# A change to a kernel

A Trainium2 kernel in raw Bass. Each change is traced through the code before it is run; then its result is given, and at the end why.

## The inputs

From the reference program:

~~~python
D_MODEL = 1024
BATCH = 1
SEQ = 1024
DEPTH = 1
RWKV_HEAD = 64
D_RWKV = D_MODEL // 2
N_RWKV_HEADS = D_RWKV // RWKV_HEAD
DECAY_LORA = 64
AAA_LORA = 64
GATE_LORA = 160
LN_X_EPS = 64e-5
D_CONV = D_MODEL // 2
CONV_WIDTH = 3
N_MEM = 256
N_XHEADS = 4
XHEAD_DIM = D_MODEL // N_XHEADS
D_FF = 4 * D_MODEL
RMS_EPS = 1e-6
SPLITS = (D_RWKV, D_RWKV, D_RWKV, DECAY_LORA, AAA_LORA, GATE_LORA,
          D_CONV, D_CONV, D_CONV,
          D_MODEL, D_MODEL)
D_IN = sum(SPLITS)
RWKV_COLS = 3 * D_RWKV + DECAY_LORA + AAA_LORA + GATE_LORA
CHUNK = 64
SB_BLOCK = 128
EPS = 1e-6
DN_HEADS = 4
DN_DK = 128
DN_DV = 128
DN_CONV = 4
SB_HEADS = 8
SB_DH = 64
DN_WIDTH = DN_HEADS * DN_DV
SB_WIDTH = SB_HEADS * SB_DH
N_BRANCH = 2
A_QKV1 = 2 * DN_HEADS * DN_DK + DN_WIDTH
A_Z1 = A_QKV1 + DN_WIDTH
A_B1 = A_Z1 + DN_HEADS
A_A1 = A_B1 + DN_HEADS
B_QKV1 = A_A1 + 3 * SB_WIDTH
B_Z1 = B_QKV1 + SB_WIDTH
G1 = B_Z1 + N_BRANCH * D_MODEL
PROJ_WIDTH = G1
_drawn_inputs = setup_inputs
def setup_inputs(seed=0):
    out = dict(first_inputs(seed))
    for name, value in second_inputs(seed + 1).items():
        if name != "x":
            out[name + "_2"] = value
    return out
def setup_inputs(seed=0):
    import zlib
    import numpy as np
    out = dict(_drawn_inputs(seed))
    spreads = {}
    factors = {'b_gate': 8.0,
     'w_lora_w': 8.0,
     'a0': 5.452,
     'k_k': 3.851,
     'k_a': 3.616,
     'ln_x_w': 3.795,
     'ln_x_b': 8.0,
     'norm_xattn': 8.0,
     'norm_mem': 6.83,
     'norm_gain_2': 4.627,
     'b_gate_2': 8.0,
     'dn_out_gain_2': 8.0,
     'sb_q_gain_2': 8.0,
     'sb_k_gain_2': 8.0}
    for name, (base, spread) in spreads.items():
        noise = np.random.default_rng([zlib.crc32(name.encode()), seed]).standard_normal(out[name].shape)
        drawn = base * np.exp(spread * noise) if base else spread * noise
        out[name] = __import__('jax').numpy.asarray(drawn.astype(out[name].dtype))
    for name, factor in factors.items():
        out[name] = (out[name] * factor).astype(out[name].dtype)
    return out
~~~

## The kernel

This version passes the check below. Parts that the changes do not touch are left out, as marked.

~~~python
from contextlib import ExitStack
import concourse.bass as bass
from concourse import mybir
F32 = mybir.dt.float32
F32R = mybir.dt.float32r
ALU = mybir.AluOpType
ACT = mybir.ActivationFunctionType
AX_X = mybir.AxisListType.X
P = 128
SEQ = 1024
HALF = 512
D = 1024
KT = D // P
# ... lines 14 to 30 left out
def wait(eng, sem, value):
    if not (isinstance(value, int) and value <= 0):
        eng.wait_ge(sem, value)
def apart(c, eng):
    eng.sem_inc(c.passed, 1)
class Steps:
    def __init__(self, sem):
        self.sem, self.total, self.shift = sem, 0, 0
    def mark(self, ins):
        ins.then_inc(self.sem, 1)
        self.total += 1
        return self.total + self.shift
    def wait(self, eng, value=None):
        wait(eng, self.sem, self.total + self.shift if value is None else value)
# ... lines 45 to 56 left out
def first(i):
# ... lines 58 to 60 left out
class Weights:
# ... lines 62 to 65 left out
        self.slots = 3 if self.per % 3 == 0 else 2
# ... lines 67 to 81 left out
        c, s, src = self.core, self.slot(u), self.sources[u](i)
# ... lines 83 to 135 left out
    def multiply_early(self, pe, parts, hi, lo, before, banks=None):
# ... lines 137 to 174 left out
    def subtract(self, eng, beside=None):
# ... lines 176 to 185 left out
    def ready(self, pe, i, u):
        pe.wait_ge(self.core.w_split, self.t0 + i * self.per + (u + 1))
    def done(self, eng, i, u):
        eng.wait_ge(self.core.tile_done, self.t0 + i * self.per + (u + 1))
    def multiply(self, pe, u, out, hi, lo, kts=range(KT), offset=0, width=HALF, before=None, half=0):
# ... lines 191 to 201 left out
class LateNorm:
    def __init__(self, c, name, weights, dst, gain=None):
        self.c, self.name, self.weights, self.dst = c, name, weights, dst
        self.gain = (lambda k: vec(c, gain, k)) if gain else (lambda k: c.both_gains[:, k:k + 1])
# ... lines 206 to 209 left out
        self.rounded, self.split, self.squared, self.added = (self.c.sem(f"{self.name}_{n}")
                                                              for n in ("rounded", "split", "squared", "added"))
        self.totalled, self.summed, self.made = (self.c.sem(f"{self.name}_{n}") for n in ("totalled", "summed", "made"))
    def round(self, act, k):
        c = self.c
        act.activation(self.dst[0][:, k], c.x[:, k], ACT.Copy, scale=self.gain(k)).then_inc(self.rounded, 1)
# ... lines 216 to 222 left out
    def dve_rest(self, dve, k):
        c = self.c
        hi, lo = self.dst
# ... lines 226 to 240 left out
    def act_root(self, act):
        act.wait_ge(self.summed, 1)
        act.activation(self.factor[:], self.c.ps[:, 4:6].rearrange("p b n -> p (b n)"), ACT.Sqrt, bias=self.c.eps[:, 0:1],
                       scale=1.0 / D).then_inc(self.made, 1)
# ... lines 245 to 285 left out
    def sem(name):
        c.stage_sems.append(ctx.enter_context(nc.semaphore(name)))
        return c.stage_sems[-1]
    c.sem = sem
    c.x = sb("x_t", [P, KT, SEQ])
    c.h_base = (nc.sbuf_base + 31) // 32 * 32
    c.h_hi = sb("h_hi", [P, KT, SEQ], F32R)
    c.h_lo = sb("h_lo", [P, KT, SEQ], F32R)
    c.w_raw = sb("w_raw", [P, 3, KT, P])
    c.w_base = (nc.sbuf_base + 31) // 32 * 32
# ... lines 296 to 312 left out
    c.ps = ctx.enter_context(nc.psum_tensor("ps", [P, 8, HALF], F32))
# ... lines 314 to 327 left out
def at(c, off, name, shape, dt=F32):
    return c.nc.alloc_sbuf_tensor_at(name, shape, dt, offset=(c.aux_base + 31) // 32 * 32 + off)
def at_h(c, off, name, shape, dt=F32):
    return c.nc.alloc_sbuf_tensor_at(name, shape, dt, offset=c.h_base + off)
# ... lines 332 to 339 left out
def add_product(c, name, weights, src, late=None):
# ... lines 341 to 393 left out
def tile_of(src, first=0):
    view = src.rearrange("(k p) n -> p k n", p=P)
    return lambda i, step=1, off=0: view[:, :, bass.ds(i * (step * P) + (first + off * P), P)]
class LastProjection:
    def __init__(self, c, w, merged):
        self.c, self.w, self.merged = c, w, merged
        raw = c.w_raw[:].rearrange("p s k n -> p s (k n)")
        self.raw = [raw[:, s] for s in range(2)]
        flat = [buf[:].rearrange("p s k n -> p s (k n)") for buf in (c.w_hi, c.w_lo)]
        self.hi, self.lo = ([part[:, k] for k in range(2)] for part in flat)
# ... lines 404 to 408 left out
        self.rounded, self.split, self.done, self.taken = (c.sem(f"last_{n}") for n in ("rounded", "split", "done", "taken"))
        self.stored, self.x_in = ([c.sem(f"last_{n}{t}") for t in range(TILES)] for n in ("stored", "x_in"))
    def fetch(self, sp, k):
        wait(sp, self.split, k - 1)
        sp.dma_start(self.raw[k % 2], self.w[k * P:(k + 1) * P, :]).then_inc(self.loaded[k % 2], 16)
# ... lines 414 to 416 left out
    def split_row(self, pool, k):
        c = self.c
        pool.wait_ge(self.loaded[k % 2], 16 * (k // 2 + 1))
        pool.tensor_tensor(self.hi[k], self.raw[k % 2], c.ones[:, 0:1].broadcast_to([P, D]), ALU.mult).then_inc(self.rounded, 1)
        pool.wait_ge(self.rounded, k + 1)
        pool.tensor_tensor(self.lo[k], self.raw[k % 2], self.hi[k].bitcast(F32), ALU.subtract).then_inc(self.split, 1)
# ... lines 423 to 430 left out
        cut = slice(half * HALF, (half + 1) * HALF)
# ... lines 432 to 443 left out
    def run(self, out):
        c = self.c
        with c.nc.Block() as block:
# ... lines 447 to 473 left out
            def _(pe):
                for k in range(2, KT):
                    pe.wait_ge(self.split, k + 1)
                    for t in range(TILES):
                        last = self.products(pe, 0, k, t)
                        if k == KT - 1:
                            last.then_inc(self.done, 1)
                for t in range(TILES):
# ... lines 482 to 484 left out
                    last.then_inc(self.done, 1)
            @block.vector
            def _(dve):
                for n in range(2 * TILES):
                    t = n % TILES
                    dve.wait_ge(self.done, n + 1)
                    dve.wait_ge(self.x_in[t], 16 * (n // TILES + 1))
                    dve.tensor_tensor(self.out[t][:], self.out[t][:], c.ps[:, t], ALU.add).then_inc(self.taken, 1)
# ... lines 493 to 503 stand in the diff
        self.down = d["w_down"][0].rearrange("(k p) n -> p k n", p=P)
# ... lines 505 to 552 stand in the diff
            sp.wait_ge(self.pooled, self.released(unit - RAW))
        into, sem = c.w_raw[:, unit % RAW], self.loaded[unit % RAW]
        if unit < KT:
            sp.dma_start(into, self.xo(unit)).then_inc(sem, 16)
            return
        g, m = divmod(unit - KT, 8)
        if m < 4:
            sp.dma_start(into, self.up(4 * g + m)).then_inc(sem, 16)
        else:
            part = self.down[:, HK * g:HK * (g + 1), 2 * P * (m - 4):2 * P * (m - 3)]
            sp.dma_start(into.rearrange("p k n -> p (k n)").rearrange("p (k n) -> p k n", k=HK), part).then_inc(sem, 16)
    def load_first(self, sp):
        for unit in range(RAW):
# ... lines 566 to 624 stand in the diff
                before(k)
            for w, a in ((w_hi, hi), (w_hi, lo), (w_lo, hi)):
                last = pe.matmul(out, w[:, k], a(k), start=start and k == 0 and w is w_hi and a is hi,
# ... lines 628 to 637 stand in the diff
                if before:
                    before(at_k)
                for w, a in ((w_hi, hi), (w_hi, lo), (w_lo, hi)):
                    for h, bank in enumerate(banks):
                        last = pe.matmul(ps[:, bank], w[:, j], a[:, at_k, h * HALF:(h + 1) * HALF],
                                         start=at_k == 0 and w is w_hi and a is hi, stop=at_k == KT - 1 and w is w_lo)
            last.then_inc(self.used, 1)
    def multiply_early(self, pe, parts, hi, lo, before, banks=None):
        self.plain_tile(pe, 0, range(2), hi, lo, before)
class MlpNorm(LateNorm):
    def __init__(self, c, aux):
        self.c, self.name = c, "norm_mlp"
        self.gain = lambda k: vec(c, "norm_mlp", k)
        self.factor = c.nc.alloc_sbuf_tensor_at("norm_mlp_factor", [P, SEQ], F32, offset=c.w_base + 4096 * RING)
# ... lines 652 to 654 left out
        self.squared, self.added, self.totalled = (c.sem(f"norm_mlp_{n}") for n in ("squared", "added", "totalled"))
        self.columned, self.inverted, self.spread, self.kept = (
            c.sem(f"norm_mlp_{n}") for n in ("columned", "inverted", "spread", "kept"))
        self.bank = 7
# ... lines 659 to 665 left out
    def dve_invert(self, dve):
        dve.wait_ge(self.columned, 1)
        dve.tensor_scalar(self.columns[:], self.c.ps[:, self.bank, 0:2 * TILES], 1.0 / D, EPS, ALU.mult, ALU.add).then_inc(self.inverted, 1)
        dve.wait_ge(self.inverted, 1)
        dve.reciprocal(self.columns[:], self.columns[:]).then_inc(self.inverted, 1)
    def pe_spread(self, pe, h):
# ... lines 672 to 674 left out
        for t in range(4):
            one = self.columns[:, 2 * (4 * h + t):2 * (4 * h + t) + 1].broadcast_to([P, P])
            last = pe.matmul(c.ps[:, self.bank, t * P:(t + 1) * P], one, c.ident[:], start=True, stop=True, skip_group_check=True)
        last.then_inc(self.spread, 1)
    def act_keep(self, act, h):
        act.wait_ge(self.spread, h + 1)
        act.copy(self.factor[:, h * HALF:(h + 1) * HALF], self.c.ps[:, self.bank]).then_inc(self.kept, 1)
def xo_mlp(c, s, src, late):
    nc, ps = c.nc, c.ps
    br_hi, br_lo = src
# ... lines 685 to 711 stand in the diff
    late.weights.begin()
    with nc.Block() as block:
        @block.sync
        def _(sp):
            for unit in range(RAW, s.units):
                s.fetch(sp, unit)
            for u in range(2):
                sp.wait_ge(s.pooled, s.released(s.units - RAW + u))
                late.weights.fetch(sp, u, 0)
        @block.gpsimd
        def _(pool):
# ... lines 723 to 732 stand in the diff
            late.weights.ahead = 2
        @block.tensor
        def _(pe):
# ... lines 736 to 778 stand in the diff
                        if k == HK - 1:
                            last.then_inc(s.used if place else half_done, 1)
            def down(g, n):
                o = s.down_op(g, n)
                for place, h in enumerate(down_halves(n)):
                    wait(pe, down_free, 16 * g + 2 * n + place - 2)
# ... lines 785 to 900 stand in the diff
                        act.wait_ge(down_free, 16 * g + 2 * n + 2)
                        late.act(act, n)
        @block.vector
        def _(dve):
# ... lines 905 to 1021 stand in the diff
                            dve.wait_ge(s.used, s.down_op(g, n) + 1)
                        else:
                            dve.wait_ge(half_done, 8 * g + n + 1)
                        dve.tensor_tensor(c.x[:, n, half[h]], c.x[:, n, half[h]], ps[:, bank_of(g, n, place)], ALU.add).then_inc(down_free, 1)
# ... lines 1026 to 1037 left out
DECAY = -0.6065306597126334
STORED = ["a_t", "r_t", "k_t", "b_t", "v_t", "bonus_t", "gate_t"]
class LoraTail:
    def __init__(self, c, weights):
        self.c, self.weights = c, weights
    def act_copy(self, act, plain, mu):
        c = self.c
        self.weights.done(act, 0, 2)
        act.copy(plain[:, 0:1], c.eps[:, 3:4]).then_inc(self.copied, 1)
        act.activation(plain[:, 1:SEQ + 1], c.ps[:, 4:6].rearrange("p b n -> p (b n)"), ACT.Copy, scale=mu).then_inc(self.copied, 1)
    def act_sigmoid(self, act, plain):
        act.wait_ge(self.mixed, 1)
        act.activation(self.c.gate_in2[0:32, :], plain[0:32, 0:SEQ], ACT.Sigmoid).then_inc(self.made, 1)
    def dve(self, dve, plain, rest):
        c = self.c
        dve.wait_ge(self.copied, 2)
        dve.scalar_tensor_tensor(out=plain[:, 0:SEQ], in0=c.ps[:, 4:6].rearrange("p b n -> p (b n)"), scalar=rest,
                                 in1=plain[:, 0:SEQ], op0=ALU.mult, op1=ALU.add).then_inc(self.mixed, 1)
def rwkv_features(c):
# ... lines 1057 to 1063 left out
    def buf(name, width=SEQ):
# ... lines 1065 to 1068 left out
    plain = [buf(f"plain_{n}", SEQ + 1) for n in "krv"]
    k, r, v_b = (p[:, 0:SEQ] for p in plain)
    log_w, a_gate, gate, kk, kf, b_b, rk, l_b, e_neg = (
        buf(n) for n in ("log_w", "a_gate", "gate", "kk", "kf", "b", "rk", "l", "e_neg"))
# ... lines 1073 to 1076 left out
    rest = buf("rest", 16)
# ... lines 1078 to 1090 left out
    src = dict(zip(STORED, (kk[:], r, kf[:], b_b[:], v_b, bonus[:], gate[:])))
# ... lines 1092 to 1094 left out
    def build(scan_in, tail):
        weights.begin()
        with nc.Block() as block:
            @block.sync
            def _(sp):
                def store(i, n, sem, count):
                    sp.wait_ge(sem, count)
# ... lines 1102 to 1187 left out
            def _(act):
# ... lines 1189 to 1202 left out
                def copy(i, n):
                    weights.done(act, i, n)
                    if n:
                        wait(act, stored[("r_t", "v_t")[n - 1]], 16 * i)
                    act.copy(plain[n][:, 0:1], c.eps[:, 3:4]).then_inc(copied, 1)
                    act.activation(plain[n][:, 1:SEQ + 1], both(2 * n), ACT.Copy,
                                   scale=vec(c, "mu_shift", i + order[n])).then_inc(copied, 1)
# ... lines 1210 to 1321 left out
        for n, src in enumerate((c.ident, c.upper, c.upper_eq)):
# ... lines 1323 to 1350 left out
def inverse_pe(pe, n, products, masks, i, dve_events, banks, n_t, t, start="tt0"):
    pe.wait_ge(masks, nth(dve_events, start if n == 1 else f"tt{n - 1}", i))
    for h in range(4):
        cut = slice(h * P, (h + 1) * P)
# ... lines 1355 to 1359 left out
        cut = slice(h * P, (h + 1) * P)
# ... lines 1361 to 1372 left out
    for bank, buf, which in ((banks[1], t, 0), (banks[2], t_t, 1)):
# ... lines 1374 to 1385 left out
def numbered(order):
    count = {}
# ... lines 1388 to 1394 left out
        self.src = [c.scratch[f"rwkv_{n}"].rearrange("a p n -> p a n") for n in STORED[:5]]
# ... lines 1396 to 1415 left out
    def wait(self, eng, i):
        eng.wait_ge(self.loaded[i % 2], 64 * (i // 2 + (1 if i % 2 else 2)))
def rwkv_scan(c, following, first_in):
    nc = c.nc
    ps = c.ps
    base = first_in.size
    def buf(name, shape, at_weights=False):
# ... lines 1423 to 1460 left out
    src = first_in.src
    loads = 12
    def product(eng, name, i):
        if i >= 0:
            eng.wait_ge(products, pe_count[name, i])
# ... lines 1466 to 1468 left out
    def copy(eng, name, i):
        if i >= 0:
            eng.wait_ge(copied, act_count[name, i])
# ... lines 1472 to 1482 left out
    with nc.Block() as block:
# ... lines 1484 to 1528 left out
        def _(pool):
# ... lines 1530 to 1533 left out
            def scale(i, n):
# ... lines 1535 to 1737 left out
        def _(act):
            act.activation(factor[:], c.lend[:].rearrange("p c (n two) -> p two c n", two=2), ACT.Exp,
                           scale=DECAY).then_inc(factored, 1)
# ... lines 1741 to 1864 left out
BRANCH = KT * SEQ * 4
def place(buf, i, h):
    return buf[:, bass.ds(i, 1), h * HALF:(h + 1) * HALF].rearrange("p a n -> p (a n)")
# ... lines 1868 to 1876 left out
        self.src = [c.scratch[f"rwkv_{n}"] for n in ("y", "bonus_t", "gate_t")]
# ... lines 1878 to 1880 left out
        cut = slice(h * HALF, (h + 1) * HALF)
# ... lines 1882 to 1885 left out
        cut = slice(h * HALF, (h + 1) * HALF)
# ... lines 1887 to 1935 left out
        self.src = [c.scratch[f"second_{n}"] for n in ("oa", "z")]
# ... lines 1937 to 1939 left out
        cut = slice(h * HALF, (h + 1) * HALF)
# ... lines 1941 to 1966 left out
        v.mark(dve.scalar_tensor_tensor(out=o, in0=o, scalar=vec(c, "dn_out_gain_2"), in1=self.root[:],
                                        op0=ALU.mult, op1=ALU.mult))
# ... lines 1969 to 1980 left out
        self.copied, self.product, self.ended, self.made, self.rounded, self.split = (
            c.sem(f"conv_{n}") for n in ("copied", "product", "ended", "made", "rounded", "split"))
# ... lines 1983 to 2053 left out
    def build(side, sig, after=None, late=None, following=lambda sp, weights: None):
# ... lines 2055 to 2163 left out
                def evict(i, u):
                    weights.done(dve, i, u)
                    wait(dve, gated, i * per + u)
                    apart(c, dve)
                    dve.tensor_tensor(fresh[:], c.ps[:, 2 * (u % 2):2 * (u % 2) + 2].rearrange("p b n -> p (b n)"), factor[:],
                                      ALU.mult).then_inc(freed, 1)
# ... lines 2170 to 2190 left out
    src = c.scratch[f"{name}_gates"]
# ... lines 2192 to 2197 left out
        scaled, made = ([c.sem(f"{name}_{n}{h}") for h in range(2)] for n in ("scaled", "made"))
# ... lines 2199 to 2325 left out
        for dst, src in self.pieces(group):
# ... lines 2327 to 2337 left out
        self.sums = at(c, 65536 + 4 * PER_BLOCK * P + 4 * N_MASKS * BLOCK, "square_sums", [P, 2 + TILES])
# ... lines 2339 to 2347 left out
        for t, src in enumerate(self.tiles):
# ... lines 2349 to 2357 left out
        def keep(buf, pattern, base, mult, op=ALU.is_ge, fill=0.0):
# ... lines 2359 to 2362 left out
        for buf, value in ((c.ident, 0.0), (c.ones, 1.0), (c.ones_64, 1.0), (c.upper, 1.0),
                           (c.upper_eq, 1.0), (c.lower, 1.0), (c.level_t, 0.0)):
# ... lines 2365 to 2415 left out
    def copy(self, dve, t):
        c = self.c
        dve.wait_ge(self.turned, t + 1)
        dst = c.x[:, :, (t - 2) * P:(t - 1) * P] if t > 1 else self.mem_t[:, :, t * P:(t + 1) * P]
        dve.tensor_copy(dst, c.ps[:, 2 * (t % 2):2 * (t % 2) + 2, :].rearrange("p b (k n) -> p (b k) n", n=P)).then_inc(self.copied, 1)
# ... lines 2421 to 2438 left out
        self.raw = [at(c, 16384 + 4096 * s, f"kv_raw{s}", [P, D]) for s in range(self.RAW)]
        self.hi = [at(c, 32768 + 4096 * s, f"kv_hi{s}", [P, D], F32R) for s in range(3)]
        self.lo = [at(c, 45056 + 4096 * s, f"kv_lo{s}", [P, D], F32R) for s in range(3)]
# ... lines 2442 to 2447 left out
        self.rounded, self.split, self.done = c.sem("kv_rounded"), c.sem("kv_split"), c.sem("kv_done")
# ... lines 2449 to 2452 left out
        half, k = divmod(j, KT)
# ... lines 2454 to 2462 left out
    def round(self, act, j):
        act.wait_ge(self.loaded[j % self.RAW], 16 * (j // self.RAW + 1))
        wait(act, self.done, j - 2)
        act.copy(self.hi[j % 3][:], self.raw[j % self.RAW][:]).then_inc(self.rounded, 1)
# ... lines 2467 to 2471 left out
        c, (half, k) = self.c, divmod(j, KT)
# ... lines 2473 to 2504 left out
        self.scaled, self.rounded, self.split = (c.sem(f"mix_{n}") for n in ("scaled", "rounded", "split"))
# ... lines 2506 to 2511 left out
        c, sums = self.c, self.start.sums
# ... lines 2513 to 2537 left out
    def round(self, act, k):
        act.wait_ge(self.scaled, k + 1)
        act.copy(self.c.h_hi[:, k], self.whole[k % 2][:]).then_inc(self.rounded, 1)
# ... lines 2541 to 2547 left out
    memory = MemoryKeys(c, start)
    norm = MixNorm(c, start)
# ... lines 2550 to 2559 left out
    plain = at(c, 20480, "lora_plain", [P, 2, SEQ + 1])
# ... lines 2561 to 2748 left out
    ps = c.ps
# ... lines 2750 to 2861 left out
SB_HEAD = 64
# ... lines 2863 to 2929 left out
def second_projections(c, late):
# ... lines 2931 to 2937 left out
    raw = at(c, 0, "p2_raw", [P, 2, SEQ + 8])
# ... lines 2939 to 2956 left out
    tapped, gated, normed, plain = (c.sem(f"p2_{n}") for n in ("tapped", "gated", "normed", "plain"))
# ... lines 2958 to 2961 left out
    gain = dict(sq="sb_q_gain_2", sk="sb_k_gain_2")
# ... lines 2963 to 2986 left out
    with nc.Block() as block:
# ... lines 2988 to 3059 left out
        def _(pe):
# ... lines 3061 to 3089 left out
            def sums(n, i):
# ... lines 3091 to 3096 left out
            for i in range(CT):
                amid = {2: ("sq", 1), 3: ("sk", 5), 4: ("q", 2), 6: ("k", 5)} if first(i) else \
                    {1: ("sq", 4), 3: ("sk", 5), 4: ("q", 2), 6: ("k", 5)}
                for u, n in enumerate(kinds):
# ... lines 3101 to 3103 left out
                    m, at_k = amid.get(u, (None, None))
# ... lines 3105 to 3117 left out
        def _(act):
# ... lines 3119 to 3122 left out
            act.activation(late.factor[:], c.ps[:, 6:8].rearrange("p b n -> p (b n)"), ACT.Sqrt, bias=c.eps[:, 5:6],
                           scale=1.0 / D).then_inc(factor_made, 1)
            act.activation(late.root[:], c.ps[:, 4:6].rearrange("p b n -> p (b n)"), ACT.Sqrt, bias=c.eps[:, 0:1],
                           scale=1.0 / D).then_inc(root_made, 1)
# ... lines 3127 to 3152 left out
            def root_of(m, i):
                act.wait_ge(summed, nth(NORM, m, i))
                wait(act, normed, nth(NORM, m, i) - 1)
                act.activation(root[:], c.ps[:, 4:6].rearrange("p b n -> p (b n)"), ACT.Sqrt,
                               bias=c.eps[:, 4:5] if m == "sq" else c.eps[:, 0:1],
                               scale=1.0 / SB_HEAD if m == "sk" else 1.0).then_inc(rooted, 1)
# ... lines 3159 to 3214 left out
        def _(dve):
# ... lines 3216 to 3259 left out
            def taps(n, i):
# ... lines 3261 to 3264 left out
                for tap in (3, 2, 1, 0):
                    scale = vec(c, "conv_w_2", i + (tap * 3 * CT + conv_row[n]))
# ... lines 3267 to 3269 left out
                    else:
                        v.wait(dve)
                        ins = dve.scalar_tensor_tensor(out=dst, in0=src, scalar=scale, in1=dst, op0=ALU.mult, op1=ALU.add)
# ... lines 3273 to 3349 left out
def delta_rule(c, following):
    nc = c.nc
    ps = c.ps
# ... lines 3353 to 3387 left out
    rest, v_new = (buf_w(n, [P, 2, P]) for n in ("rest", "v_new"))
# ... lines 3389 to 3391 left out
    w_base = 20480
# ... lines 3393 to 3405 left out
    def numbered(order):
        count = {}
# ... lines 3408 to 3413 left out
    def product(eng, name, j):
        if j >= 0:
            eng.wait_ge(products, pe_count[name, j])
# ... lines 3417 to 3419 left out
    def copy(eng, name, j):
        if j >= 0:
            eng.wait_ge(copied, act_count[name, j])
# ... lines 3423 to 3918 left out
class StickInputs:
    def __init__(self, c):
        self.c = c
        raw, hi, lo = c.w_base - 12288, c.w_base, c.w_base + 12288
# ... lines 3923 to 3925 left out
        self.src = {n: c.scratch[f"second_s{n}"] for n in "qkv"}
# ... lines 3927 to 3934 left out
def stick_breaking(c, following, inputs):
    nc = c.nc
    offset = 0
# ... lines 3938 to 3968 left out
    ps = c.ps
# ... lines 3970 to 4157 left out
def first_block(c):
# ... lines 4159 to 4167 left out
    c.br_lo = at(c, BRANCH, "branch_lo", [P, KT, SEQ], F32R)
    side = RwkvOutput(c)
    merge_weights, merge_1 = merge(c, "mix", d["w_proj_a"][0], d["w_proj_b"][0])
    sig = [at(c, BRANCH + 4 * (CT + n) * SEQ, f"mix_sig{n}", [P, SEQ])[:] for n in range(2)]
    gate(side, sig, after=ShortConv(c, side, merge_weights))
    out_weights = residual_weights(c, d["w_out_mix"][0])
    merge_1(out_weights)
    h, branches = (c.h_hi, c.h_lo), (c.br_hi, c.br_lo)
    query_weights, query = queries(c)
# ... lines 4177 to 4183 stand in the diff
    return final
def build(nc, dram, out):
    with ExitStack() as ctx:
        c = open_core(nc, ctx, dram)
# ... lines 4188 to 4190 left out
def kernel(**inputs):
# ... lines 4192 to 4196 left out
    dram = {name: nc.dram_tensor(f"in_{name}_dram", list(arrays[f"in_{name}_dram"].shape), F32, kind="ExternalInput").ap()
            for name in _INS}
    out = nc.dram_tensor("out_0_dram", [1, SEQ, D], F32, kind="ExternalOutput").ap()
# ... lines 4200 to 4203 left out
~~~

## The check

Each version is built for the chip and then run in the instruction-level simulator with its race detector on. The run must end, and the outputs must be finite and agree with the reference within bounds. A version can fail by a data race, a semaphore race, a deadlock, NaN or inf, wrong values, a read of memory that it has not written, or a refusal by the build. The simulator fills memory that was never written with NaN and refuses most reads of bytes that still belong to an earlier tile. The race detector takes semaphore waits and drains, with what follows from them, as order. Queue order serves between TensorE's matmuls and transposes, except in the row-tile case below; on another engine it does not order a compute instruction's write after an earlier compute instruction's read, whatever the distance. It also counts as data races, when nothing orders them, two engines on one PSUM bank and 32-partition quadrant, reads included; two matmuls from different row tiles of one tiling mode into one bank and quadrant; and two Pool instructions in which different Q7 cores both read or both write the same 16 partitions, the cores being counted from each operand's start partition. A wait on an engine's compute instruction covers its earlier compute instructions. Most reads of SBUF or PSUM bytes last written under another tensor's name are refused, padding included.

## Change 1, to the kernel above

~~~diff
--- before.py
+++ after.py
@@ -493,11 +493,8 @@
 RAW, RING = 3, 5
 HK = KT // 2
 GROUPS = 8
-class MlpStream:
-    PAIR_OPS, GROUP_OPS = 7, 22
-    SUM1, LO0, SUM3, LO1, LO2, SUM4, SUM5, LO3, LO4, LO5, LO6 = range(1, 12)
-    LO = (LO0, LO1, LO2, LO3, LO4, LO5, LO6)
-    SUMS = {1: SUM1, 3: SUM3, 4: SUM4, 5: SUM5}
+class HalfStream:
+    GROUP_OPS = 16
     def __init__(self, c):
         self.c, d = c, c.dram
         self.xo, self.up = tile_of(d["w_xo"][0]), tile_of(d["w_up"][0])
@@ -505,48 +502,30 @@
         slots = [(c.nc.alloc_sbuf_tensor_at(f"op_hi{s}", [P, HK, P], F32R, offset=c.w_base + 4096 * s),
                   c.nc.alloc_sbuf_tensor_at(f"op_lo{s}", [P, HK, P], F32R, offset=c.w_base + 4096 * s + 2048)) for s in range(RING)]
         self.slots = slots
-        self.sums = [c.nc.alloc_sbuf_tensor_at(f"op_sum{s}", [P, HK, P], F32, offset=c.w_base + 4096 * s + 2048) for s in range(RING)]
         self.loaded = [c.sem(f"op_loaded{s}") for s in range(RAW)]
         self.rounded, self.pooled, self.used = (c.sem(f"op_{n}") for n in ("rounded", "pooled", "used"))
         self.units, self.total = KT + 8 * GROUPS, 2 * KT + self.GROUP_OPS * GROUPS
-    def pair_op(self, g, q):
-        return 2 * KT + self.GROUP_OPS * g + self.PAIR_OPS * q
+    def up_op(self, g, n):
+        return 2 * KT + self.GROUP_OPS * g + 2 * n
     def down_op(self, g, n):
-        return self.pair_op(g, 2) + n
-    def pair_pool(self, g, q):
-        return 2 * KT + 30 * g + 11 * q
-    def down_pool(self, g, n):
-        return self.pair_pool(g, 2) + n
+        return 2 * KT + self.GROUP_OPS * g + KT + n
     def hi(self, o):
-        return self.slots[(o + 1) % RING][0]
+        return self.slots[(o + 4) % RING][0]
     def lo(self, o):
-        return self.slots[(o + 1) % RING][1]
-    def sum(self, o):
-        return self.sums[(o + 1) % RING][:]
+        return self.slots[(o + 4) % RING][1]
     def place(self, o):
         if o < 2 * KT:
-            return "plain", o // 2, o % 2, o + 1
+            return o // 2, self.raw(o // 2, o % 2)
         g, m = divmod(o - 2 * KT, self.GROUP_OPS)
-        if m >= 2 * self.PAIR_OPS:
-            n = m - 2 * self.PAIR_OPS
-            return "down", KT + 8 * g + 4 + n // 2, n % 2, self.down_pool(g, n) + 1
-        q, m = divmod(m, self.PAIR_OPS)
-        return "pair", KT + 8 * g + 2 * q, m, self.pair_pool(g, q)
-    def ready(self, o):
-        kind, unit, m, count = self.place(o)
-        return count + self.LO[m] if kind == "pair" else count
+        unit = KT + 8 * g + m // 2
+        return unit, self.raw(unit, m % 2) if m < KT else self.raw_down(unit, m % 2)
     def raw(self, unit, half):
         return self.c.w_raw[:, unit % RAW, half * HK:(half + 1) * HK]
     def raw_down(self, unit, half):
         whole = self.c.w_raw[:, unit % RAW].rearrange("p k n -> p (k n)").rearrange("p (k n) -> p k n", k=HK)
         return whole[:, :, half * P:(half + 1) * P]
     def released(self, unit):
-        if unit < KT:
-            return 2 * unit + 2
-        g, m = divmod(unit - KT, 8)
-        if m >= 4:
-            return self.down_pool(g, 2 * (m - 4) + 1) + 1
-        return self.pair_pool(g, m // 2) + (self.LO6 if m % 2 else self.SUM5)
+        return 2 * unit + 2
     def fetch(self, sp, unit):
         c = self.c
         if unit >= RAW:
@@ -566,59 +545,27 @@
             self.fetch(sp, unit)
     def wait_loaded(self, eng, unit):
         eng.wait_ge(self.loaded[unit % RAW], 16 * (unit // RAW + 1))
-    def source(self, o):
-        kind, unit, m, count = self.place(o)
-        if kind == "plain":
-            return unit, self.raw(unit, m)
-        if kind == "down":
-            return unit, self.raw_down(unit, m)
-        if m in self.SUMS:
-            return None, self.sum(o)
-        return unit + (m == 6), self.raw(unit + (m == 6), 0 if m == 0 else 1)
     def round(self, act, o):
         if o >= self.total:
             return
-        kind, unit, m, count = self.place(o)
+        unit, src = self.place(o)
         wait(act, self.used, o - RING + 1)
-        at_unit, src = self.source(o)
-        if at_unit is None:
-            act.wait_ge(self.pooled, count + self.SUMS[m])
-        else:
-            self.wait_loaded(act, at_unit)
+        self.wait_loaded(act, unit)
         act.copy(self.hi(o)[:], src).then_inc(self.rounded, 1)
     def round_pool(self, pool, o):
-        at_unit, src = self.source(o)
-        self.wait_loaded(pool, at_unit)
+        unit, src = self.place(o)
+        self.wait_loaded(pool, unit)
         pool.tensor_tensor(self.hi(o)[:], src, self.c.ones[:].unsqueeze(1).broadcast_to([P, HK, P]), ALU.mult).then_inc(self.rounded, 1)
     def rest(self, pool, o):
-        at_unit, src = self.source(o)
+        unit, src = self.place(o)
         pool.wait_ge(self.rounded, o + 1)
         pool.tensor_tensor(self.lo(o)[:], src, self.hi(o)[:].bitcast(F32), ALU.subtract).then_inc(self.pooled, 1)
-    def sum_into(self, pool, o, a, b, op, after):
-        wait(pool, self.used, o - RING + 1)
-        wait(pool, self.pooled, after)
-        pool.tensor_tensor(self.sum(o), a, b, op).then_inc(self.pooled, 1)
     def split_first(self, pool):
         for o in range(RING):
             self.round_pool(pool, o)
             self.rest(pool, o)
-    def pool_pair(self, pool, g, q):
-        o, unit, count = self.pair_op(g, q), KT + 8 * g + 2 * q, self.pair_pool(g, q)
-        a11, a12, a21, a22 = self.raw(unit, 0), self.raw(unit, 1), self.raw(unit + 1, 0), self.raw(unit + 1, 1)
-        s1, s2 = self.sum(o + 1), self.sum(o + 3)
-        self.wait_loaded(pool, unit + 1)
-        self.sum_into(pool, o + 1, a21, a22, ALU.add, 0)
-        self.wait_loaded(pool, unit)
-        self.rest(pool, o)
-        self.sum_into(pool, o + 3, s1, a11, ALU.subtract, count + self.SUM1)
-        self.rest(pool, o + 1)
-        self.rest(pool, o + 2)
-        self.sum_into(pool, o + 4, a21, a11, ALU.subtract, 0)
-        self.sum_into(pool, o + 5, a12, s2, ALU.subtract, count + self.SUM3)
-        for m in (3, 4, 5, 6):
-            self.rest(pool, o + m)
     def product(self, pe, o, out, hi, lo, start=True, stop=True, before=None):
-        pe.wait_ge(self.pooled, self.ready(o))
+        pe.wait_ge(self.pooled, o + 1)
         w_hi, w_lo = self.hi(o), self.lo(o)
         for k in range(HK):
             if before:
@@ -628,10 +575,12 @@
                                  stop=stop and k == HK - 1 and w is w_lo, skip_group_check=True)
         return last
     def plain_tile(self, pe, k, banks, hi, lo, before=None):
+        self.tile(pe, 2 * k, banks, hi, lo, before)
+    def tile(self, pe, at_op, banks, hi, lo, before=None):
         ps = self.c.ps
         for half in range(2):
-            o = 2 * k + half
-            pe.wait_ge(self.pooled, self.ready(o))
+            o = at_op + half
+            pe.wait_ge(self.pooled, o + 1)
             w_hi, w_lo = self.hi(o), self.lo(o)
             for j in range(HK):
                 at_k = HK * half + j
@@ -685,27 +634,15 @@
     half = [slice(0, HALF), slice(HALF, SEQ)]
     hid_hi, hid_lo = (at(c, BRANCH + 16384 * n, f"hid_{name}", [P, HK, SEQ], F32R) for n, name in enumerate(("hi", "lo")))
     rectified = at(c, BRANCH + 16384, "hid_rectified", [P, HK, SEQ])
-    t3, t4 = ([at(c, 16384 * n + 8192 * m, f"mlp_t{n + 3}{'hl'[m]}", [P, HK, HALF], F32R) for m in range(2)] for n in range(2))
-    t2 = [at(c, 2 * BRANCH + 8192 * m, f"mlp_t2{'hl'[m]}", [P, HK, HALF], F32R) for m in range(2)]
     norm = MlpNorm(c, 2 * BRANCH + 16384)
-    kept_fifth = at(c, 2 * BRANCH + 16384, "mlp_fifth", [P, HALF])
     assert c.aux_base + 32 + 2 * BRANCH + 16384 + 4096 + 8 * TILES <= 229376
     gain = norm.gain
-    A, B, C, DD, E = range(5)
-    added, diffed, zed, formed = (c.sem(f"xo_{n}") for n in ("added", "diffed", "zed", "formed"))
-    h_rounded, h_split, t_rounded, t_split = (c.sem(f"mlp_{n}") for n in ("h_rounded", "h_split", "t_rounded", "t_split"))
-    xcopied, xadded = c.sem("mlp_xcopied"), c.sem("mlp_xadded")
+    added = c.sem("xo_added")
+    h_rounded, h_split = (c.sem(f"mlp_{n}") for n in ("h_rounded", "h_split"))
     evicted, hid_rounded, hid_ready = c.sem("hid_evicted"), c.sem("hid_rounded"), c.sem("hid_ready")
     half_done, down_free = c.sem("down_half_done"), c.sem("down_free")
-    def fifth(p):
-        return kept_fifth[:] if p else rectified[:, HK - 1, half[1]]
-    b11 = [lambda k, buf=buf: buf[:, k, half[0]] for buf in (c.h_hi, c.h_lo)]
-    t1 = [lambda k, buf=buf: buf[:, k, half[1]] for buf in (c.h_hi, c.h_lo)]
-    b21 = [lambda k, buf=buf: buf[:, HK + k, half[0]] for buf in (c.h_hi, c.h_lo)]
-    b22 = [lambda k, buf=buf: buf[:, HK + k, half[1]] for buf in (c.h_hi, c.h_lo)]
-    t2_at, t3_at, t4_at = ([lambda k, buf=buf: buf[:, k] for buf in t] for t in (t2, t3, t4))
     def down_halves(n):
-        return (1, 0) if n == 0 else (0, 1)
+        return 0, 1
     def bank_of(g, n, place):
         return 5 + (16 * g + 2 * n + place) % 3
     late.begin()
@@ -723,10 +660,8 @@
             for o in range(RING, 2 * KT):
                 s.rest(pool, o)
             for g in range(GROUPS):
-                for q in range(2):
-                    s.pool_pair(pool, g, q)
-                for n in range(KT):
-                    s.rest(pool, s.down_op(g, n))
+                for o in range(s.up_op(g, 0), s.up_op(g + 1, 0)):
+                    s.rest(pool, o)
             for u in range(2):
                 pool.wait_ge(s.used, s.total - 2 + u)
                 late.weights.split_tile(pool, 0, u)
@@ -736,43 +671,30 @@
             for k in range(1, KT):
                 wait(pe, added, k - 1)
                 s.plain_tile(pe, k, (2 * (k % 2), 2 * (k % 2) + 1), br_hi, br_lo)
-            def pair(g, q):
-                p, o = 2 * g + q, s.pair_op(g, q)
-                def after_split(sem, first):
-                    return (lambda k: pe.wait_ge(sem, first + k + 1)) if p == 0 else None
-                if p:
-                    pe.wait_ge(hid_ready, 4 * p - 3)
-                else:
+            def up(g, n):
+                m = HK * g + n
+                for u in range(2):
+                    wait(pe, hid_ready, 2 * m + u - 3)
+                if m == 0:
                     pe.wait_ge(added, KT - 1)
-                s.product(pe, o, ps[:, A], *b11, before=after_split(h_split, 0)).then_inc(s.used, 1)
-                wait(pe, hid_ready, 4 * p - 2)
-                s.product(pe, o + 1, ps[:, E], *t1, before=after_split(t_split, 0)).then_inc(s.used, 1)
-                pe.wait_ge(xcopied, 3 * p + 1)
-                s.product(pe, o + 2, ps[:, A], *b21, start=False, before=after_split(h_split, HK)).then_inc(s.used, 1)
-                s.product(pe, o + 3, ps[:, B], *t2_at, start=False, before=after_split(t_split, HK)).then_inc(s.used, 1)
-                if p == 0:
+                s.tile(pe, s.up_op(g, n), (2 * (n % 2), 2 * (n % 2) + 1), c.h_hi, c.h_lo,
+                       (lambda k: pe.wait_ge(h_split, k + 1)) if m == 0 else None)
+                if m == 0:
                     norm.pe_columns(pe)
-                pe.wait_ge(xadded, 2 * p + 1)
-                s.product(pe, o + 4, ps[:, B], *t3_at, start=False, before=after_split(t_split, 2 * HK)).then_inc(s.used, 1)
-                if p == 0:
+                if m == 1:
                     norm.pe_spread(pe, 0)
-                s.product(pe, o + 5, ps[:, C], *b22, start=False).then_inc(s.used, 1)
-                if p == 0:
                     norm.pe_spread(pe, 1)
-                pe.wait_ge(xcopied, 3 * p + 3)
-                s.product(pe, o + 6, ps[:, DD], *t4_at, start=False, before=after_split(t_split, 3 * HK)).then_inc(s.used, 1)
             def down_first(g):
                 o, done = s.down_op(g, 0), 8 * g
-                pe.wait_ge(s.pooled, s.ready(o))
+                pe.wait_ge(s.pooled, o + 1)
                 for place in range(2):
                     wait(pe, down_free, 16 * g + place - 2)
                 if g == 0:
-                    pe.wait_ge(t_split, 4 * HK)
                     pe.wait_ge(norm.kept, 2)
                 w_hi, w_lo = s.hi(o), s.lo(o)
                 for k in range(HK):
                     for place, h in enumerate(down_halves(0)):
-                        pe.wait_ge(hid_ready, done + (4, 4, 7 - h, 6 + 2 * (1 - h))[k] if k != 2 else done + (5, 7)[h])
+                        pe.wait_ge(hid_ready, done + 2 * k + h + 1)
                         for w, a in ((w_hi, hid_hi), (w_hi, hid_lo), (w_lo, hid_hi)):
                             last = pe.matmul(ps[:, bank_of(g, 0, place)], w[:, k], a[:, k, half[h]],
                                              start=k == 0 and w is w_hi and a is hid_hi, stop=k == HK - 1 and w is w_lo)
@@ -785,116 +707,38 @@
                     last = s.product(pe, o, ps[:, bank_of(g, n, place)], lambda k: hid_hi[:, k, half[h]], lambda k: hid_lo[:, k, half[h]])
                     last.then_inc(s.used if place else half_done, 1)
             for g in range(GROUPS):
-                for q in range(2):
-                    pair(g, q)
+                for n in range(HK):
+                    up(g, n)
                 down_first(g)
                 for n in range(1, KT):
                     down(g, n)
             late.weights.multiply_early(pe, [([ps[:, 0], ps[:, 1]], range(KT))], *late.dst, lambda k: pe.wait_ge(late.split, k + 1))
         @block.scalar
         def _(act):
-            def form_bank(k):
-                return 6 + k % 2
-            def scaled(k, bank):
-                act.activation(ps[:, bank], c.x[:, k, half[1]], ACT.Copy, scale=gain(k)).then_inc(zed, 1)
-            def round_t2(k):
-                act.wait_ge(formed, k + 1)
-                act.copy(t2[0][:, k], ps[:, form_bank(k)]).then_inc(t_rounded, 1)
             s.round(act, RING)
             for k in range(KT):
                 if k:
                     s.round(act, 2 * k + 4)
                     s.round(act, 2 * k + 5)
                 act.wait_ge(added, k + 1)
-                if k < HK:
-                    act.activation(c.h_hi[:, k, half[0]], c.x[:, k, half[0]], ACT.Copy, scale=gain(k)).then_inc(h_rounded, 1)
-                    act.wait_ge(diffed, k + 1)
-                    act.activation(c.h_hi[:, k, half[1]], ps[:, 4 + k % 2], ACT.Copy, scale=gain(k)).then_inc(t_rounded, 1)
-                else:
-                    wait(act, t_split, k - 1 if k >= HK + 2 else 0)
-                    scaled(k, form_bank(k))
-                    act.activation(c.h_hi[:, k], c.x[:, k], ACT.Copy, scale=gain(k)).then_inc(h_rounded, 1)
-                    if k > HK:
-                        round_t2(k - HK - 1)
+                act.activation(c.h_hi[:, k], c.x[:, k], ACT.Copy, scale=gain(k)).then_inc(h_rounded, 1)
                 norm.square(act, k)
-            round_t2(HK - 1)
-            def seed_u(p):
-                act.wait_ge(s.used, s.pair_op(p // 2, p % 2) + 1)
-                wait(act, xadded, 2 * p)
-                act.copy(ps[:, B], ps[:, A]).then_inc(xcopied, 1)
-            def keep_fifth(p):
-                act.wait_ge(s.used, s.pair_op(p // 2, p % 2) + 2)
-                wait(act, xadded, 2 * p)
-                act.copy(fifth(p), ps[:, E]).then_inc(xcopied, 1)
-            def seed_last(p):
-                act.wait_ge(s.used, s.pair_op(p // 2, p % 2) + 5)
-                wait(act, hid_ready, 4 * p)
-                act.copy(ps[:, DD], ps[:, B]).then_inc(xcopied, 1)
-            def round_hidden(p, n, k, h, bank):
-                act.wait_ge(evicted, 4 * p + n + 1)
-                act.copy(hid_hi[:, 2 * (p % 2) + k, half[h]], ps[:, bank]).then_inc(hid_rounded, 1)
-            def begin_third(k):
-                wait(act, t_split, 2 * HK + k - 1 if k > 1 else k * (HK + 3))
-                scaled(HK + k, 5 + k % 2)
-            def begin_fourth(k):
-                act.wait_ge(t_split, 2 * HK + k + 3 if k < 2 else 3 * HK + k - 1)
-                scaled(HK + k, 5 + k % 2)
-            def round_third(k):
-                act.wait_ge(formed, HK + k + 1)
-                act.copy(t3[0][:, k], ps[:, 5 + k % 2]).then_inc(t_rounded, 1)
-            def round_fourth(k):
-                act.wait_ge(formed, 2 * HK + k + 1)
-                act.copy(t4[0][:, k], ps[:, 5 + k % 2]).then_inc(t_rounded, 1)
-            o = s.pair_op(0, 0)
-            seed_u(0)
-            s.round(act, o + 4)
-            keep_fifth(0)
-            s.round(act, o + 5)
-            begin_third(0)
-            begin_third(1)
-            for k in range(HK):
-                round_third(k)
-                if k + 2 < HK:
-                    begin_third(k + 2)
-            s.round(act, o + 6)
-            begin_fourth(0)
-            begin_fourth(1)
-            round_fourth(0)
-            begin_fourth(2)
-            seed_last(0)
-            norm.act_keep(act, 0)
-            round_fourth(1)
-            begin_fourth(3)
-            s.round(act, o + 7)
-            round_fourth(2)
-            round_fourth(3)
-            norm.act_keep(act, 1)
-            s.round(act, o + 8)
-            round_hidden(0, 0, 0, 0, A)
-            s.round(act, o + 9)
-            round_hidden(0, 1, 1, 1, E)
-            round_hidden(0, 2, 0, 1, C)
-            s.round(act, o + 10)
-            round_hidden(0, 3, 1, 0, DD)
+            def round_hidden(m, h):
+                act.wait_ge(evicted, 2 * m + h + 1)
+                act.copy(hid_hi[:, m % HK, half[h]], ps[:, 2 * (m % 2) + h]).then_inc(hid_rounded, 1)
             for g in range(GROUPS):
-                for q in range(2):
-                    p, o = 2 * g + q, s.pair_op(g, q)
-                    if p == 0:
-                        continue
-                    seed_u(p)
+                for n in range(HK):
+                    m, o = HK * g + n, s.up_op(g, n)
                     s.round(act, o + 4)
-                    keep_fifth(p)
+                    if m == 1:
+                        norm.act_keep(act, 0)
+                        norm.act_keep(act, 1)
+                        for h in range(2):
+                            round_hidden(0, h)
                     s.round(act, o + 5)
-                    s.round(act, o + 6)
-                    round_hidden(p, 0, 0, 0, A)
-                    s.round(act, o + 7)
-                    seed_last(p)
-                    s.round(act, o + 8)
-                    round_hidden(p, 1, 1, 1, E)
-                    s.round(act, o + 9)
-                    round_hidden(p, 2, 0, 1, C)
-                    s.round(act, o + 10)
-                    round_hidden(p, 3, 1, 0, DD)
+                    if m:
+                        for h in range(2):
+                            round_hidden(m, h)
                 for n in range(KT):
                     s.round(act, s.down_op(g, n) + 4)
                     if g == GROUPS - 1:
@@ -905,117 +749,43 @@
             v = c.v_steps
             def split_b(k):
                 dve.wait_ge(h_rounded, k + 1)
-                cut = half[0] if k < HK else slice(0, SEQ)
-                dve.scalar_tensor_tensor(out=c.h_lo[:, k, cut], in0=c.x[:, k, cut], scalar=gain(k), in1=c.h_hi[:, k, cut].bitcast(F32),
+                dve.scalar_tensor_tensor(out=c.h_lo[:, k], in0=c.x[:, k], scalar=gain(k), in1=c.h_hi[:, k].bitcast(F32),
                                          op0=ALU.mult, op1=ALU.subtract).then_inc(h_split, 1)
-            def split_t1(k):
-                dve.wait_ge(t_rounded, k + 1)
-                dve.scalar_tensor_tensor(out=c.h_lo[:, k, half[1]], in0=ps[:, 4 + k % 2], scalar=gain(k),
-                                         in1=c.h_hi[:, k, half[1]].bitcast(F32), op0=ALU.mult, op1=ALU.subtract).then_inc(t_split, 1)
-            def less(k, h, bank):
-                v.mark(dve.scalar_tensor_tensor(out=ps[:, bank], in0=c.x[:, k, half[h]], scalar=gain(k), in1=ps[:, bank],
-                                                op0=ALU.mult, op1=ALU.subtract))
-                v.wait(dve)
-            def form_t2(k):
-                dve.wait_ge(zed, k + 1)
-                less(k, 1, 6 + k % 2)
-                less(k, 0, 6 + k % 2)
-                dve.sem_inc(formed, 1)
-            def form_t3(k):
-                dve.wait_ge(zed, HK + k + 1)
-                less(k, 1, 5 + k % 2)
-                dve.sem_inc(formed, 1)
-            def form_t4(k):
-                dve.wait_ge(zed, 2 * HK + k + 1)
-                less(k, 1, 5 + k % 2)
-                less(k, 0, 5 + k % 2)
-                less(HK + k, 0, 5 + k % 2)
-                dve.sem_inc(formed, 1)
-            def split_t(t, n, k, bank):
-                dve.wait_ge(t_rounded, HK * n + k + 1)
-                dve.tensor_tensor(t[1][:, k], ps[:, bank], t[0][:, k].bitcast(F32), ALU.subtract).then_inc(t_split, 1)
             for k in range(KT):
                 dve.wait_ge(s.used, 2 * k + 2)
                 dve.tensor_tensor(c.x[:, k], c.x[:, k], ps[:, 2 * (k % 2):2 * (k % 2) + 2, :].rearrange("p b n -> p (b n)"),
                                   ALU.add).then_inc(added, 1)
-                if k < HK:
-                    dve.wait_ge(added, k + 1)
-                    dve.tensor_tensor(ps[:, 4 + k % 2], c.x[:, k, half[1]], c.x[:, k, half[0]], ALU.subtract).then_inc(diffed, 1)
                 if k:
                     split_b(k - 1)
-                    if k <= HK:
-                        split_t1(k - 1)
-                    else:
-                        form_t2(k - 1 - HK)
-                        if k > HK + 1:
-                            split_t(t2, 1, k - 2 - HK, 6 + k % 2)
                 if k > 1:
                     norm.dve_add(dve, k - 1)
-            form_t2(HK - 1)
             split_b(KT - 1)
-            split_t(t2, 1, HK - 2, 6)
-            split_t(t2, 1, HK - 1, 7)
             norm.dve_total(dve)
-            def add_fifth(p):
-                o = s.pair_op(p // 2, p % 2)
-                dve.wait_ge(s.used, o + 4)
-                dve.wait_ge(xcopied, 3 * p + 2)
-                dve.tensor_tensor(ps[:, C], ps[:, B], fifth(p), ALU.add).then_inc(xadded, 1)
-            def end_fifth(p):
-                o = s.pair_op(p // 2, p % 2)
-                dve.wait_ge(s.used, o + 5)
-                dve.wait_ge(xcopied, 3 * p + 3)
-                dve.tensor_tensor(ps[:, E], ps[:, B], fifth(p), ALU.add).then_inc(xadded, 1)
-            def evict(p, product, k, h, bank):
-                dve.wait_ge(s.used, s.pair_op(p // 2, p % 2) + product + 1)
-                r = rectified[:, 2 * (p % 2) + k, half[h]]
+            def evict(m, h):
+                if h == 0:
+                    dve.wait_ge(s.used, s.up_op(m // HK, m % HK) + 2)
+                bank, r = 2 * (m % 2) + h, rectified[:, m % HK, half[h]]
                 v.mark(dve.scalar_tensor_tensor(out=r, in0=ps[:, bank], scalar=0.0, in1=norm.factor[:, half[h]], op0=ALU.max,
                                                 op1=ALU.mult))
                 v.wait(dve)
                 dve.scalar_tensor_tensor(out=ps[:, bank], in0=ps[:, bank], scalar=0.0, in1=r, op0=ALU.max,
                                          op1=ALU.mult).then_inc(evicted, 1)
-            def split_hidden(p, n, k, h, bank):
-                at_k = 2 * (p % 2) + k
-                dve.wait_ge(hid_rounded, 4 * p + n + 1)
-                dve.tensor_tensor(hid_lo[:, at_k, half[h]], ps[:, bank], hid_hi[:, at_k, half[h]].bitcast(F32),
+            def split_hidden(m, h):
+                dve.wait_ge(hid_rounded, 2 * m + h + 1)
+                dve.tensor_tensor(hid_lo[:, m % HK, half[h]], ps[:, 2 * (m % 2) + h], hid_hi[:, m % HK, half[h]].bitcast(F32),
                                   ALU.subtract).then_inc(hid_ready, 1)
-            form_t3(0)
-            form_t3(1)
-            split_t(t3, 2, 0, 5)
-            form_t3(2)
-            split_t(t3, 2, 1, 6)
-            add_fifth(0)
-            form_t3(3)
-            split_t(t3, 2, 2, 5)
             norm.dve_invert(dve)
-            split_t(t3, 2, 3, 6)
-            form_t4(0)
-            form_t4(1)
-            split_t(t4, 3, 0, 5)
-            form_t4(2)
-            split_t(t4, 3, 1, 6)
-            form_t4(3)
-            split_t(t4, 3, 2, 5)
-            split_t(t4, 3, 3, 6)
             dve.tensor_tensor(c.both_gains[:], c.vec[:, c.col["norm_final"]:c.col["norm_final"] + KT],
                               c.vec[:, c.col["norm_gain_2"]:c.col["norm_gain_2"] + KT], ALU.mult).then_inc(late.gains, 1)
             for g in range(GROUPS):
-                for q in range(2):
-                    p = 2 * g + q
-                    if p == 0:
+                for n in range(HK):
+                    m = HK * g + n
+                    if m == 0:
                         dve.wait_ge(norm.kept, 2)
-                    evict(p, 2, 0, 0, A)
-                    if p:
-                        add_fifth(p)
-                    split_hidden(p, 0, 0, 0, A)
-                    end_fifth(p)
-                    dve.wait_ge(xadded, 2 * p + 2)
-                    evict(p, 4, 1, 1, E)
-                    evict(p, 5, 0, 1, C)
-                    split_hidden(p, 1, 1, 1, E)
-                    evict(p, 6, 1, 0, DD)
-                    split_hidden(p, 2, 0, 1, C)
-                    split_hidden(p, 3, 1, 0, DD)
+                    for h in range(2):
+                        evict(m, h)
+                    for h in range(2):
+                        split_hidden(m, h)
                 for n in range(KT):
                     for place, h in enumerate(down_halves(n)):
                         if place:
@@ -4177,7 +3947,7 @@
     late = LateNorm(c, "norm_xattn", query_weights, branches, "norm_xattn")
     add_product(c, "out_mix", out_weights, h, late)
     query(late)
-    stream = MlpStream(c)
+    stream = HalfStream(c)
     attention(c, stream)
     final = LateNorms(c, second_weights(c), h)
     xo_mlp(c, stream, branches, final)
~~~

### Trace

1. Hunks in order.
 (a) `MlpStream` becomes `HalfStream`: `GROUP_OPS` 22 to 16, pair constants gone.
 (b) `op_sum` buffers gone; slots become `(o + 4) % RING`; `place`, `released` and `up_op` are renumbered.
 (c) `sum_into` and `pool_pair` gone; `round`, `round_pool` and `rest` take their source from `place`.
 (d) `plain_tile` goes through a new `tile(at_op, ...)`.
 (e) `t2`, `t3`, `t4`, `kept_fifth` and eight semaphores gone; `down_halves` is always `0, 1`.
 (f) Pool: one `rest` per op.
 (g) PE: `pair` becomes `up`, on banks 0-3; bank 7 norm work moves; `down_first` has new `hid_ready` counts.
 (h) Act: whole-row `h_hi`, `round_hidden(m, h)`, a new `round` order.
 (i) DVE: whole-row `split_b`, `evict(m, h)`, `split_hidden(m, h)`.
 (j) The constructor call.

2. Numbering. There are 16 xo ops, then 16 per group, so `total` = 144 and `units` = 72. `up_op(0,0..3)` = 16, 18, 20, 22; `down_op(0,0..7)` = 24..31; `up_op(1,0)` = 32. For o = 20, m = 4 and the unit is 8+2 = 10, whose fetch is `self.up(2)`. For o = 26, m = 10 and the unit is 13, fetched with m = 5: down columns 256..511, and `raw_down(13, 0)` takes 256..383, which is output tile n = 2. Op 143 has unit 8+56+7 = 71, half 1. Each unit has exactly two ops, 2u and 2u+1, so `released` = 2u+2 is exact.

3. Is a slot rewritten early? `wait(act, self.used, o - RING + 1)` needs ops through o-5 done, the previous owner of the slot. `used` must rise once per op: `tile` has `last.then_inc(self.used, 1)` inside `for half`; `down_first` and `down` raise it once, on place 1. That is 8+8 per group. Pool writes `lo` after `rounded` o+1, which follows Act's wait. The raw slot is refilled after `pooled`, which follows both readers. Closed.

4. Does the new slot phase clash with the later weights? Pool waits `s.used, s.total - 2 + u`, that is 142 and 143. Ops 139..143 sit in slots 3, 4, 0, 1, 2. `StickInputs` places hi at `c.w_base` and lo 12288 bytes on. If `late.weights` uses that layout, tile 0 covers slots 0 and 3, and tile 1 covers slots 1 and 4. Used 142 frees 3, 4 and 0; used 143 frees 1. The old numbering ended on the same slots (191 and 192 mod 5 are 1 and 2). The raw fetch waits `pooled` 140 and 142, the last ops of units 69 and 70, in raw slots 0 and 1. Closed on that layout. The attention lines that call `split_first` are left out; all five slots are filled there in both versions, in another rotation.

5. xo phase. Act rounds op 5, then 2k+4 and 2k+5 for k = 1..7: ops 6..19. `round(19)` needs used 15, the first half of tile 7, whose PE wait is `added` 6. Act then writes `h_hi[:, k]` after `added` k+1, and DVE's `split_b(k-1)` waits `h_rounded`. No cycle. `norm.square`, `dve_add` and `dve_total` keep their relative order; their bodies are left out.

6. First up tiles. `up(0,0)` waits `added` 7, so xo tile 6 has left banks 0 and 1. Its `before` waits `h_split` 1..8. Does anything order `up(0,1)` on banks 2 and 3 after DVE's read of xo tile 7? The waits 2·1+u-3 are -1 and 0, so empty. But PE has already passed `h_split` 8, whose DVE instruction follows `added` 8. Closed.

7. Bank 7. PE does tile 0, `pe_columns`, tile 1, spread 0, spread 1. DVE does `dve_total`, then `dve_invert`, which needs `columned`. Act does `round(20)` (used 16), `round(21)` (used 17), `round(22)` (used 18), then both `act_keep`. Tile 1's ops 18 and 19 were rounded in the xo loop, so spread 0 is reached. Is PE's rewrite of bank 7 ordered? The opening lines of `pe_spread` are left out. In the old code, the external wait before spread 0 was `xadded` 1, raised before `dve_invert`, and no external wait on `kept` stood between the spreads. Those orders therefore had to come from inside `pe_spread`, and its body is unchanged. Old bank 7 users `t2` and `form_bank` are gone; `down_first` still waits `norm.kept` 2 before job 2 takes bank 7.

8. Could Act deadlock with PE? `up(0,2)` waits `hid_ready` 1 and 2. Act's `round_hidden(0, h)` comes after the keeps and needs `evicted` 1 and 2; DVE's `evict(0)` needs kept 2 and used 18. All available. `round(23)` needs used 19; `round_hidden(1)` needs evicted 4, from used 20. `round(24)` and `round(25)` need used 20 and 21; op 20 runs since `hid_ready` 2 needs only m = 0. At m = 3, `round(27)` needs used 23, op 22, hence `hid_ready` 4, rounded in the previous trip. Down continues with 28..35, each needing used 24..31; group 1 starts with 36. In the last group, rounds from 144 return at once. Progress holds.

9. Banks and hidden data. `up(m)` needs `hid_ready` 2(m-1), so m-2 has left the same pair. DVE evicts h = 0 then 1 while Act reads only a bank already counted in `evicted`; `split_hidden` waits `hid_rounded` 2m+h+1. No two engines share a bank unordered. `evict(m,1)` lacks its own used wait, but h = 0 waited for the tile's second op, which covers both banks.

10. `rectified` and `hid_lo` share BRANCH+16384. Is a name mix read? `evict` writes r, waits with `v.wait`, then reads it into the PSUM result; `split_hidden` overwrites those bytes as `hid_lo` only after `hid_rounded`, which follows `evicted`. That also orders the same-engine write after read. In the next group `evict` waits used of an up tile, behind all PE down reads of `hid_lo`. For m = 0 used 18 covers the reads of `br_lo`. Act's `hid_hi` write inherits the order through `evicted`.

11. Down. `hid_ready` value 8g+2k+h+1 equals 2(4g+k)+h+1, exact. Job j takes bank 5+j%3 and waits `down_free` j-2, so j-3 has left. Place 0 is h = 0 for PE and DVE alike, through the same `down_halves`. DVE's rewrite of `c.x` follows its `split_b` read through `h_split`, PE and `used`; Act's h reads of x are covered through `h_rounded`.

12. Values and legality. relu(z)·relu(z)·factor, with factor 1/(mean+eps), is the squared normed relu; `gain` sits in `h`. Each up tile sums eight k rows in three split products, `start` only on at_k 0 hi·hi for each bank. Evictions have one PSUM input; SBUF inputs start at partition 0. The final `multiply_early` takes banks 0 and 1, whose last user m = 30 is covered by `hid_ready` 64.

13. No fault was found. The riskiest access is `rectified` over `hid_lo`, closed by `dve.wait_ge(hid_rounded, 2 * m + h + 1)` and the used wait in `evict`. Residual doubt lies in the attention lines and norm bodies left out. The forecast is a pass.

Verdict before the run: it passes the check (chance of passing: 88 in 100).

### Result

The version passed the check. It also gave the right result on a Trainium2 chip.

## Why change 1 passed

A near version read memory that it had not written, or went out of bounds:

~~~text
RuntimeError: Attempt to read data for sbuf tensor op_hi3_9531 (id: 139) accessed memory that's potentially conflicting with
  - w_lo (line 283, 
~~~

From that version to this one:

~~~diff
--- before.py
+++ after.py
@@ -511,7 +511,7 @@
         return 2 * KT + self.GROUP_OPS * g + KT + n
     def hi(self, o):
-        return self.slots[(o + 1) % RING][0]
+        return self.slots[(o + 4) % RING][0]
     def lo(self, o):
-        return self.slots[(o + 1) % RING][1]
+        return self.slots[(o + 4) % RING][1]
     def place(self, o):
         if o < 2 * KT:
~~~

The fragile place is the handover of the weight slots at the end of `xo_mlp`. Pool waits `pool.wait_ge(s.used, s.total - 2 + u)`, so with `total` = 144 it begins `late.weights.split_tile(pool, 0, 0)` at used 142, when only ops 0 to 141 are done.

If `w_lo` starts 12288 bytes above `c.w_base`, as `StickInputs` lays out its own hi and lo, tile 0 needs slots 0 and 3 and tile 1 needs slots 1 and 4. The message agrees: `op_hi3`, at offset 4096·3 = 12288, conflicts with `w_lo`.

`return self.slots[(o + 4) % RING][0]` keeps it right. Ops 139 to 143 take slots 3, 4, 0, 1, 2. Used 142 frees slots 0 and 3, and used 143 frees slot 1, with slot 4 free already.

With `(o + 1)` the same ops take slots 0, 1, 2, 3, 4, so op 142 sits in slot 3 and op 143 in slot 4. Tile 0's `w_lo` is then written while op 142 still has to be multiplied. The refused read is likely PE's in `product`. The rule, that most reads of bytes last written under another name are refused, is the checker's; the message shows it.

`MlpStream` was safe with `(o + 1)` because its total was 192: ops 190 and 191 sat in slots 1 and 2.

The trace in hindsight. The forecast was right, and step 4 decided it with the correct slots; it rested on a guessed layout ("Closed on that layout"), which the near version's message supports.

Step 1, "eight semaphores gone": seven go (`diffed`, `zed`, `formed`, `t_rounded`, `t_split`, `xcopied`, `xadded`).

Step 7, "the external wait before spread 0 was `xadded` 1": product o + 4 also waited `t_split` up to 12, raised by `split_t(t3, 2, 3, 6)` after `norm.dve_invert(dve)`, so its inference from the old code fails for spread 0. The opening lines of `pe_spread` are left out.

Step 8, "rounded in the previous trip": `hid_ready` 4 comes from tile 1, rounded in trip m = 1, two before m = 3.

The pass settles the doubts on bank 7, the norm bodies and attention's use of `split_first`.

To carry over. When a change alters the op count of a ring whose bytes pass to another buffer at the end, recompute which slots the last ops occupy and compare them with the bytes each early handover wait lets the next owner write.
